# A change to a kernel

A Trainium2 kernel in raw Bass. Each change is traced through the code before it is run; then its result is given, and at the end why.

## The inputs

From the reference program:

~~~python
D_MODEL = 1024
BATCH = 1
SEQ = 128
DEPTH = 2
DEC_BATCH = 1
DEC_SEQ = 1024
PAST_LEN = 128
GRID_W = 64
MIX_W = D_MODEL
MLSTM_W = D_MODEL // 4
MLSTM_HEADS = 4
MLSTM_DH = MLSTM_W // MLSTM_HEADS
N_GATES = 4 * MLSTM_HEADS
CHUNK = 64
CONV_CH = D_MODEL // 4
CONV_WIDTH = 31
CONV_PAD = CONV_WIDTH // 2
MLA_W = D_MODEL // 2
MLA_HEADS = 8
MLA_V = MLA_W // MLA_HEADS
MLA_NOPE = 64
MLA_ROPE = 32
MLA_QK = MLA_NOPE + MLA_ROPE
Q_RANK = 256
KV_RANK = 128
Q_BLOCK = 128
ROPE_BASE = 10000.0
D_FF = (8 * D_MODEL + 3 * 256 - 1) // (3 * 256) * 256
EPS = 1e-6
IN_SIZES = (MLSTM_W, MLSTM_W, MLSTM_W, MLSTM_W, N_GATES, 2 * CONV_CH, Q_RANK, KV_RANK, MLA_ROPE)
IN_COLS = 4 * MLSTM_W + N_GATES + 2 * CONV_CH + Q_RANK + KV_RANK + MLA_ROPE
kernel_name = 'hybrid_mlstm_conv_mla_dit_step'
~~~

The reference program's inputs, by name, type and shape:

~~~text
x_prompt: float32 [1, 128, 1024]
x_sample: float32 [1, 1024, 1024]
cache_ckv: float32 [1, 2, 128, 128]
cache_krope: float32 [1, 2, 128, 32]
state_C: float32 [1, 2, 2, 4, 64, 64]
state_n: float32 [1, 2, 2, 4, 64]
state_m: float32 [1, 2, 2, 4]
c: float32 [1, 1024]
c_ctx: float32 [1024]
w_ada: float32 [2, 1024, 6144]
b_ada: float32 [2, 6144]
norm1_g: float32 [2, 1024]
w_in: float32 [2, 1024, 1968]
b_gates: float32 [2, 16]
mlstm_norm_g: float32 [2, 256]
conv_dw_w: float32 [2, 31, 256]
conv_dw_b: float32 [2, 256]
conv_ln_g: float32 [2, 256]
conv_ln_b: float32 [2, 256]
conv_pw_w: float32 [2, 256, 256]
mla_cq_g: float32 [2, 256]
mla_w_uq: float32 [2, 256, 768]
mla_ckv_g: float32 [2, 128]
mla_w_ukv: float32 [2, 128, 1024]
mla_qn_g: float32 [2, 96]
mla_kn_g: float32 [2, 96]
w_out: float32 [2, 1024, 1024]
norm2_g: float32 [2, 1024]
ffn_w_gu: float32 [2, 1024, 5632]
ffn_w_down: float32 [2, 2816, 1024]
~~~

## The kernel

This version passes the check below. Parts that the changes do not touch are left out, as marked.

~~~python
from contextlib import ExitStack
import concourse.bass as bass
import numpy as np
from concourse import mybir
F32 = mybir.dt.float32
F32R = mybir.dt.float32r
ACT = mybir.ActivationFunctionType
ALU = mybir.AluOpType
AX = mybir.AxisListType
P = 128
D_MODEL = 1024
SEQ = 128
DEC_SEQ = 1024
PAST = 128
DEPTH = 2
# ... lines 16 to 30 left out
EPS = 1e-6
NEG = -1e30
TOK = SEQ + DEC_SEQ
TILES = TOK // P
KC = D_MODEL // P
BLK = 384
NB = TOK // BLK
FC = D_FF // P
# ... lines 39 to 45 left out
V_BADA, V_N1, V_N2, V_MNG, V_DWB, V_LNG, V_LNB, V_CQG, V_CKVG, V_DW = 0, 48, 56, 64, 66, 68, 70, 72, 74, 75
# ... lines 47 to 52 left out
NVEC = V_KC + 1
# ... lines 54 to 58 left out
ADA_PE = 6
ADA_CUTS = (0, 7, 10)
LATE = 24
LAST = 48 - 16 - LATE
STRIDE = 4096
class Chain:
    def __init__(self, eng, sem, layer):
        self.eng, self.sem, self.base, self.n = eng, sem, layer * STRIDE, 0
    def inc(self, ins):
        self.n += 1
        ins.then_inc(self.sem, 1)
    def settle(self, back=0):
        self.eng.wait_ge(self.sem, self.base + (self.n - back))
# ... lines 72 to 74 left out
    def enter(self, i, size):
        self.outer, self.size = (self.base, self.n), size
        self.base, self.n = self.base + self.n + i * size, 0
    def leave(self, count):
        self.settle()
        if self.size > self.n:
            self.eng.sem_inc(self.sem, self.size - self.n)
        self.base, self.n = self.outer[0], self.outer[1] + count * self.size
    def end_layer(self):
        self.settle()
        assert self.n <= STRIDE, self.n
        if STRIDE > self.n:
            self.eng.sem_inc(self.sem, STRIDE - self.n)
class Signal:
    def __init__(self, sem, per_layer, first=0):
# ... lines 90 to 96 stand in the diff
        def sb(name, shape, dt=F32, where=ctx):
            return where.enter_context(nc.sbuf_tensor(name, shape, dt))
        cst = sb("cst", [P, C_ROPE])
# ... lines 100 to 106 stand in the diff
        krt = sb("krt", [P, KTILES, ROPE])
        normed = diag[0:32 * NB, :, :].rearrange("p t n -> p (t n)").rearrange("p (i n) -> p i n", n=BLK)
        mrow = sb("mrow", [DH, 4, TILES])
        wx = ExitStack()
        wada_p = sb("wada_p", [P, ADA_PE, KC, P], F32, wx)
        wada_v = sb("wada_v", [P, 16 - ADA_PE, D_MODEL], F32, wx)
# ... lines 113 to 128 left out
        wada_l = sb("wada_l", [P, 4, KC, P], F32, lx2)
# ... lines 130 to 146 left out
        wada_z = sb("wada_z", [P, 4, TOK], F32, zx)
        zx.close()
        z = sb("z", [P, 8, TOK])
# ... lines 150 to 155 stand in the diff
        w_raw = sb("w_raw", [P, 2, KC * P], F32, s2)
        w_hi = sb("w_hi", [P, 2, KC * P], F32R, s2)
        w_lo = sb("w_lo", [P, 2, KC * P], F32R, s2)
# ... lines 159 to 166 stand in the diff
        reset = sb("reset", [DH, TOK], F32, s4r)
        ra = sb("ra", [P, TOK], F32, s4r)
# ... lines 169 to 176 left out
        crow = sb("crow", [P, 2, D_MODEL], F32, cx)
# ... lines 178 to 213 left out
        s8 = ExitStack()
        f_raw = sb("f_raw", [P, 2, KC * P], F32, s8)
        gu_hi = sb("gu_hi", [P, 2, 2, KC, P], F32R, s8)
        gu_lo = sb("gu_lo", [P, 2, 2, KC, P], F32R, s8)
        g_hi = sb("g_hi", [P, 2, TOK], F32R, s8)
        g_lo = sb("g_lo", [P, 2, TOK], F32R, s8)
        d_hi = sb("d_hi", [P, 2, D_MODEL], F32R, s8)
# ... lines 221 to 226 stand in the diff
        def banks(b, n=NB):
            return ps[:, b:b + n, 0:BLK]
        def blocks(ap):
            return ap.rearrange("p (b n) -> p b n", n=BLK)
        def spread(ap, n):
            return ap.unsqueeze(len(ap.shape)).to_broadcast([*ap.shape, n])
        def sig(name, per, first=0):
            return Signal(ctx.enter_context(nc.semaphore(name)), per, first)
        NG = FC // 2
        const_in = sig("const_in", 0)
        cond_ok = sig("cond_ok", 0)
        vec_in = sig("vec_in", 16)
        crow_in = sig("crow_in", 16)
        crow_ok = sig("crow_ok", 1)
        ada1_in = sig("ada1_in", 16)
        ada1_vin = [sig(f"ada1_vin{i}", 16) for i in range(2)]
        ada1_used = sig("ada1_used", 1)
        ada2_in = [sig(f"ada2_in{i}", LATE // 4 * 16) for i in range(4)]
        ada2_used = sig("ada2_used", LATE)
        ada3_in = [sig(f"ada3_in{i}", LAST // 4 * 16) for i in range(4)]
        ada3_used = sig("ada3_used", LAST)
        mod_ok = sig("mod_ok", 1)
        sq_ok = sig("sq_ok", 2 * KC)
        sq_used = sig("sq_used", 2 * KC)
        rs_var = sig("rs_var", 4)
# ... lines 252 to 254 left out
        rs_rows = sig("rs_rows", 2)
# ... lines 256 to 259 left out
        w_in_ = [sig(f"w_in{i}", 12 * 16) for i in range(2)]
        w_hi_ok = sig("w_hi_ok", 24)
        w_lo_ok = sig("w_lo_ok", 24)
        w_used = sig("w_used", 24)
        z_free_a = sig("z_free_a", 14)
        z_free_d = sig("z_free_d", 10)
# ... lines 266 to 357 left out
        f_gu = sig("f_gu", 6 * NG, first=1)
        f_silu = sig("f_silu", 6 * NG)
        f_act = sig("f_act", 6 * NG, first=1)
# ... lines 361 to 366 stand in the diff
        A = nc.scalar.activation
        V = nc.vector
        MM = nc.tensor.matmul
# ... lines 370 to 380 left out
        def _(sp):
            sp.dma_start(cst[:, :], const[:, 0:C_ROPE]).then_inc(const_in.sem, 16)
# ... lines 383 to 398 stand in the diff
                def ada2(first, last):
# ... lines 400 to 419 stand in the diff
                sp.dma_start(cst_st[:, 1], c0[bass.ds(l, 1)].rearrange("a p d j n -> (a p) d j n")).then_inc(ml_c0.sem, 16)
                sp.wait_ge(cq_ok.sem, cq_ok.at(l, 2))
                sp.dma_start(o_ckv[bass.ds(l, 1)].rearrange("a p n -> (a p) n"), zc(Z_CKV)[:, 0:SEQ]).then_inc(ckv_out.sem, 16)
# ... lines 423 to 426 left out
                sp.dma_start(o_c[bass.ds(l, 1)].rearrange("a p d j n -> (a p) d j n"), cst_st[:, 0]).then_inc(st_out.sem, 16)
                sp.dma_start(o_m[bass.ds(l, 1), 0].rearrange("a p n -> (a p) n"), rb[DH:DH + 4, SEQ - 1:SEQ]).then_inc(st_out.sem, 16)
# ... lines 429 to 438 stand in the diff
                sp.dma_start(krt[:, TILES, :], ctx_kr[bass.ds(l, 1)].rearrange("a p n -> (a p) n")).then_inc(at_in.sem, 16)
                sp.dma_start(rope_in[:, :, :, :], const[:, C_ROPE:NCONST].rearrange("p (w t n) -> p w t n", w=2, n=ROPE)).then_inc(at_in.sem, 16)
                for h in range(2):
                    sp.dma_start(hw[:, h], whd[bass.ds(l, 1), h].rearrange("a p n -> (a p) n")).then_inc(hw_in[h].sem, 16)
# ... lines 443 to 449 left out
                for n in range(16, 24):
                    if n >= 18:
                        sp.wait_ge(w_hi_ok.sem, w_hi_ok.at(l, n - 1))
                        sp.wait_ge(w_lo_ok.sem, w_lo_ok.at(l, n - 1))
                    sp.dma_start(w_raw[:, n % 2], wout[bass.ds(l, 1), n - 16].rearrange("a p n -> (a p) n")) \
                        .then_inc(w_in_[n % 2].sem, 16)
# ... lines 456 to 463 left out
                def gu_src(f, part):
# ... lines 465 to 470 stand in the diff
                    for n in range(4):
                        ff(n % 2, f_hi_ok.at(l, g * 6 + (6 + n - 1)),
                           wgu[bass.ds(l, 1), bass.ds(g * 2 + (2 + n // 2), 1), :, n % 2].rearrange("a b p n -> (a b p) n"))
                for n in range(2):
                    ff(n, f_hi_ok.at(l, 6 * (NG - 1) + 4 + n - 1), wdn[bass.ds(l, 1), 2 * (NG - 1) + n].rearrange("a p n -> (a p) n"))
            sp.wait_ge(f_res.sem, f_res.at(DEPTH, 0))
            sp.dma_start(yout, x[:, :, :]).then_inc(y_out.sem, 16)
            sp.wait_ge(y_out.sem, 16)
            sp.wait_ge(ckv_out.sem, ckv_out.at(DEPTH, 0))
            sp.wait_ge(st_out.sem, st_out.at(DEPTH, 0))
            sp.wait_ge(spilled.sem, spilled.at(DEPTH, 0))
        @block.tensor
        def _(pe):
            for s in (f_dn, at_pv, f_gu):
                pe.sem_inc(s.sem, s.first)
# ... lines 486 to 492 stand in the diff
                        mm = MM(ps[32 * b:32 * b + 32, 6, 0:BLK], ones[:, 0:32], nsq[:, c % 2, b * BLK:(b + 1) * BLK],
                                start=(c == 0), stop=(c == KC - 1))
                    mm.then_inc(sq_used.sem, 1)
                def rows(which):
                    pe.wait_ge(rs_inv.sem, rs_inv.at(l, which + 1))
                    for b in range(NB):
                        mm = MM(ps[:, b, 0:BLK], ones[32 * b:32 * b + 1, :], normed[32 * b:32 * b + 1, 2, :], start=True, stop=True)
                    mm.then_inc(rs_row.sem, 1)
                def halves_ok(which, k):
                    s = alo_ok[k % 2]
                    pe.wait_ge(s.sem, s.at(l, which * KC // 2 + k // 2 + 1))
# ... lines 504 to 510 left out
                def chunk3(n):
                    pe.wait_ge(w_lo_ok.sem, w_lo_ok.at(l, n + 1))
                    if n in (3, 5):
                        pe.wait_ge(z_free_d.sem, z_free_d.at(l, n // 2))
                    elif n >= 18:
                        pe.wait_ge(z_free_d.sem, z_free_d.at(l, n - 15))
# ... lines 517 to 525 left out
                def modulation(bank, c, weights):
# ... lines 527 to 536 stand in the diff
                for k in range(KC):
# ... lines 538 to 638 left out
                for b in range(NB):
                    for c in range(2):
# ... lines 641 to 647 stand in the diff
                for c in range(2):
                    for t in range(TILES):
                        mm = MM(ps[:, 4, t:t + 1], cvsq[:, c, t * P:(t + 1) * P], ones[:, 0:1],
# ... lines 651 to 773 left out
                for u in range(UNITS):
# ... lines 775 to 781 stand in the diff
                        head(i * 2 + e, e, LATER, True, i + 1)
# ... lines 783 to 791 left out
                pe.wait_ge(z_free_d.sem, z_free_d.at(l, 10))
                rows(1)
                pe.wait_ge(rs_rows.sem, rs_rows.at(l, 2))
# ... lines 795 to 825 left out
                def group(g, v0):
                    for v in range(v0, 6):
                        unit(v, g)
                    unit(0, g + 1)
                    down(g)
# ... lines 831 to 845 left out
        def _(act):
            act.wait_ge(const_in.sem, 48)
# ... lines 848 to 859 stand in the diff
                def norm(which):
                    act.wait_ge(rs_var.sem, rs_var.at(l, (1, 4)[which]))
                    A(normed[:, 1, :], normed[:, 0, :], ACT.Sqrt).then_inc(rs_root.sem, 1)
                    act.wait_ge(rs_row.sem, rs_row.at(l, which + 1))
                    A(blocks(inv_rows[:, :]), banks(0), ACT.Copy).then_inc(rs_rows.sem, 1)
                def highs(which):
                    for c in range(KC):
                        act.wait_ge(nh_ok.sem, nh_ok.at(l, which * KC + c + 1))
                        if c % 2:
                            ins = A(a_hi[:, c, :], nt[:, 1, :], ACT.Copy)
                        else:
                            for s, part in REQUESTS:
                                ins = A(a_hi[:, c, part], nt[:, 0, part], ACT.Identity, bias=mod[:, 24 * which + c, s:s + 1])
                        ins.then_inc(ahi_ok.sem, 1)
                def w_high(n):
                    act.wait_ge(w_in_[n % 2].sem, w_in_[0].at(l, 16 * (n // 2 + 1)))
# ... lines 876 to 890 stand in the diff
                    if n < 4:
                        if n % 2 == 0:
                            act.wait_ge(w_used.sem, w_used.at(l, n + 1))
                            if n:
                                act.wait_ge(z_free_d.sem, z_free_d.at(l, 1))
                            A(blocks(sigb[:, :]), src, ACT.Sigmoid).then_inc(z_free_a.sem, 1)
                    else:
# ... lines 898 to 904 stand in the diff
                    if n + 2 < 16:
                        w_high(n + 2)
                    if n == 13:
# ... lines 908 to 914 left out
                        A(lf[:, :], ra[0:DH, :], ACT.Ln, bias=ones[0:DH, 0:1]).then_inc(ml_ln.sem, 1)
                act.wait_ge(w_used.sem, w_used.at(l, 16))
                act.wait_ge(z_free_a.sem, z_free_a.at(l, 14))
                A(lsq_b[:, :, :], z2[:, 0:2, :], ACT.Square).then_inc(c_sq.sem, 1)
                A(lsq_a[:, :], z2[:, 2, :], ACT.Square).then_inc(c_sq.sem, 1)
# ... lines 920 to 956 left out
                for c in range(2):
                    aa = A(csq[:, c, :], csq[:, c, :], ACT.Silu, bias=vecs[:, V_LNB + c:V_LNB + c + 1],
                           scale=vecs[:, V_LNG + c:V_LNG + c + 1])
# ... lines 960 to 1040 left out
                with act.Fori(0, H // 2 - 1) as i:
# ... lines 1042 to 1045 left out
                    own.leave(H // 2 - 1)
                head(H - 2, 0, H // 2 - 1, LATER, True, False)
# ... lines 1048 to 1053 stand in the diff
                    square(1, n - 16)
                act.wait_ge(w_used.sem, w_used.at(l, 24))
                def f_high(slot, count, dst, used_sem, used):
                    act.wait_ge(f_in[slot].sem, f_in[0].at(l, count))
                    if used_sem is not None:
                        act.wait_ge(used_sem.sem, used)
                    A(dst, f_raw[:, slot], ACT.Copy).then_inc(f_hi_ok.sem, 1)
                def silu(v, g):
# ... lines 1062 to 1064 left out
                    A(sg[:, v % 2, :], ps[:, 2 * (v % 2), 0:BLK], ACT.Silu).then_inc(f_silu.sem, 1)
                for n in range(2):
                    f_high(n, 16, gu_hi[:, 0, n], None, None)
                norm(1)
# ... lines 1069 to 1074 stand in the diff
                        f_high(n, 32 + g * 48 + 16, d_hi[:, n], f_dn, f_dn.at(l, g * 24))
                    silu(1, g)
                    silu(2, g)
                    for n in range(2):
                        f_high(n, 32 + g * 48 + 32, gu_hi[:, 0, n], f_gu, f_gu.at(l, g * 6 + 3))
                    for v in range(3, 6):
                        silu(v, g)
                    for n in range(2):
                        f_high(n, 32 + g * 48 + 48, gu_hi[:, 1, n], f_gu, f_gu.at(l, g * 6 + 6))
                    silu(0, g + 1)
# ... lines 1085 to 1093 left out
        def _(dve):
            for s in (f_res, at_y, f_act):
                dve.sem_inc(s.sem, s.first)
            dve.wait_ge(const_in.sem, 48)
# ... lines 1098 to 1103 stand in the diff
                    for s in range(2):
                        if own.n > 1:
# ... lines 1106 to 1113 stand in the diff
                        ins = TS(small[:, TILES * i:TILES * (i + 1)], sums, 1.0 / width, EPS, ALU.mult, ALU.add)
                    ins.then_inc(rs_var.sem, 1)
# ... lines 1116 to 1118 left out
                def diagonals(dst=diag, at=0):
                    return TT(dst[:, :, :], ident.unsqueeze(1).to_broadcast([P, TILES, P]), spread(small[:, 40 + at:40 + at + TILES], P), ALU.mult)
                row = flat[:, 0:TOK]
                def first_modulation(part):
# ... lines 1123 to 1143 stand in the diff
                            s = alo_ok[c % 2]
                            dve.wait_ge(s.sem, s.at(l, which * KC // 2 + c // 2))
                        for s, part in REQUESTS:
# ... lines 1147 to 1153 left out
                    for c in range(0, KC, 2):
                        normalised(c + 1)
                        dve.wait_ge(ahi_ok.sem, ahi_ok.at(l, which * KC + c + 1))
# ... lines 1157 to 1162 left out
                dve.wait_ge(f_res.sem, f_res.at(l, 0))
# ... lines 1164 to 1167 left out
                def late_modulation(first, last):
                    for m in range(first, last):
                        dve.wait_ge(ada2_in[m % 4].sem, ada2_in[m % 4].at(l, 16 * (m // 4 + 1)))
# ... lines 1171 to 1178 stand in the diff
                    TT(u[:, c, CONV_PAD:CONV_PAD + SEQ], ps[:, b0, 0:SEQ], sigb[:, 0:SEQ], ALU.mult)
# ... lines 1180 to 1187 stand in the diff
                        tap = vecs[:, V_DW + c * CONV_WIDTH + k:V_DW + c * CONV_WIDTH + k + 1]
                        if k == 0:
                            own.inc(TS(yc[:, c, 0:Y_LEN], u[:, c, 0:Y_LEN], tap, vecs[:, V_DWB + c:V_DWB + c + 1], ALU.mult, ALU.add))
# ... lines 1191 to 1193 left out
                        else:
                            own.settle()
# ... lines 1196 to 1201 stand in the diff
                V.memset(mrow[:, 0:2, :], 0.0)
                link(V.memset(rr[:, :], 0.0))
# ... lines 1204 to 1263 left out
                for i in range(TILES):
# ... lines 1265 to 1275 left out
                    for d, t in enumerate(tiles):
                        dve.wait_ge(ml_pv.sem, ml_pv.at(l, 2 * i + d + 1))
                        ds = slice(4 * d, 4 * d + 4)
# ... lines 1279 to 1371 left out
                def output(h, e, o):
# ... lines 1373 to 1378 left out
                    TT(ya[half, (e + o) % 2, 0:n], ps[0:DH, bank, 0:n], rec[0:DH, 0:n], ALU.mult).then_inc(at_y.sem, 1)
# ... lines 1380 to 1392 left out
                pointwise_low(0)
                split(0, 0)
# ... lines 1395 to 1403 stand in the diff
                    for e in range(2):
                        head(i * 2 + e, e, True, True)
# ... lines 1406 to 1409 left out
                def f_low(slot, count, dst, hi):
                    dve.wait_ge(f_hi_ok.sem, f_hi_ok.at(l, count))
                    TT(dst, f_raw[:, slot], hi.bitcast(F32), ALU.subtract).then_inc(f_lo_ok.sem, 1)
# ... lines 1413 to 1416 left out
                def residual(dst, bank0, gate, sem):
                    STT(dst[:, 0:SEQ], ps[:, bank0, 0:SEQ], gate[:, 0:1], dst[:, 0:SEQ], ALU.mult, ALU.add)
                    STT(dst[:, SEQ:BLK], ps[:, bank0, SEQ:BLK], gate[:, 1:2], dst[:, SEQ:BLK], ALU.mult, ALU.add)
                    STT(blocks(dst[:, BLK:TOK]), banks(bank0 + 1, 2), gate[:, 1:2], blocks(dst[:, BLK:TOK]),
                        ALU.mult, ALU.add).then_inc(sem, 1)
                for n in range(16, 24):
                    dve.wait_ge(w_used.sem, w_used.at(l, n + 1))
                    residual(x[:, n - 16, :], 3 * (n % 2), mod[:, n, :], z_free_d.sem)
                dve.wait_ge(z_free_d.sem, z_free_d.at(l, 10))
# ... lines 1426 to 1428 left out
                def product(v, g):
# ... lines 1430 to 1433 left out
                    TT(g_lo[:, f, b], at[:, v % 2, :], g_hi[:, f, b].bitcast(F32), ALU.subtract).then_inc(f_act.sem, 1)
                def fold(g):
                    for o in range(KC):
                        gate = mod[:, 40 + o, :]
                        for b in range(NB):
# ... lines 1439 to 1447 left out
                            ins.then_inc(f_res.sem, 1)
                for n in range(2, 4):
                    gu_low(n)
# ... lines 1451 to 1474 stand in the diff
                    product(v, NG - 1)
                fold(NG - 1)
                dve.wait_ge(f_res.sem, f_res.at(l + 1, 0))
                own.end_layer()
        @block.gpsimd
        def _(pool):
            pool.sem_inc(at_done.sem, at_done.first)
            G = nc.gpsimd
            for l in range(DEPTH):
                own = Chain(pool, pool_own, l)
                link = own.link
                def w_low(n):
                    pool.wait_ge(w_hi_ok.sem, w_hi_ok.at(l, n + 1))
                    G.tensor_tensor(w_lo[:, n % 2, :], w_raw[:, n % 2, :], w_hi[:, n % 2, :].bitcast(F32), ALU.subtract).then_inc(w_lo_ok.sem, 1)
                def low_halves(which):
# ... lines 1490 to 1500 stand in the diff
                    for d, t in enumerate((i, (TILES - i) % TILES)):
                        if i:
                            pool.wait_ge(ml_pv.sem, ml_pv.at(l, 2 * (i - 1) + d + 1))
                        G.tensor_tensor(kw[:, d], kt[:, t, :].rearrange("p (h d) -> p h d", h=HEADS_M),
                                        spread(cols[:, 1, t, 4 * d:4 * d + 4], DH), ALU.mult).then_inc(ml_kw.sem, 1)
                pool.wait_ge(at_in.sem, at_in.at(l, 48))
                for t0, tl, vg in ((0, TILES, V_QN), (TILES, KTILES, V_KN)):
# ... lines 1508 to 1511 left out
                    for b in range(2):
                        ins = G.tensor_tensor(pairs[0][:, :, :, b, :], pairs[1][:, :, :, b, :],
                                              gp[:, :, 1 - b, :].unsqueeze(1).to_broadcast([P, tl, 2, 8]), ALU.mult)
                ins.then_inc(at_tab.sem, 1)
                def first(h):
# ... lines 1517 to 1522 left out
                    for b in range(2):
                        ins = G.tensor_tensor(s_[:, :, :, b, :], x_[:, :, :, 1 - b, :], sines[:, :, :, b, :], ALU.mult)
# ... lines 1525 to 1533 left out
                def head(h, e, i0, i2):
# ... lines 1535 to 1540 left out
                    if isinstance(h, int) and h == H - 1:
# ... lines 1542 to 1544 left out
                        pool.wait_ge(w_lo_ok.sem, w_lo_ok.at(l, 18))
# ... lines 1546 to 1557 left out
                pool.wait_ge(at_done.sem, at_done.at(l, 3 * H))
# ... lines 1559 to 1564 stand in the diff
    cst[:, C_ID:C_ID + P] = np.eye(P)
# ... lines 1566 to 1591 left out
def kernel(**inputs):
# ... lines 1593 to 1596 left out
    L = DEPTH
    def fm(a):
        return a.T.reshape(-1, P, a.shape[0]).transpose(1, 0, 2)
    arr = {}
# ... lines 1601 to 1603 left out
    vec = np.zeros((L, P, NVEC), f32)
# ... lines 1605 to 1612 left out
    for part, col in gates.items():
# ... lines 1614 to 1618 left out
    for at, name in ((V_QC, "mla_qn_g"), (V_KC, "mla_kn_g")):
        vec[:, 0:NOPE, at], vec[:, NOPE:, at] = g[name][:, 0:NOPE], 1.0
    arr["vec"] = vec
    arr["const"], arr["mconst"] = constants()
    def tiles(w):
# ... lines 1624 to 1631 stand in the diff
        misc[:, :, part:part + 4] = w[:, :, 1024 + col:1028 + col]
# ... lines 1633 to 1636 left out
    arr["win"] = tiles(np.concatenate(cols, 2)).reshape(L, 16, P, KC * P)
    arr["wout"] = tiles(g["w_out"]).reshape(L, KC, P, KC * P)
# ... lines 1639 to 1649 left out
    arr = {k: np.ascontiguousarray(v) for k, v in arr.items()}
# ... lines 1651 to 1661 left out
    return tuple(np.ascontiguousarray(v) for v in (
        y[None, :SEQ], y[None, SEQ:], ckv, kr, cn[None, ..., :DH], cn[None, ..., DH], r["o_m"].reshape(1, L, 2, HEADS_M)))
~~~

## The check

Each version is built for the chip and then run in the instruction-level simulator with its race detector on. The run must end, and the outputs must be finite and agree with the reference within bounds. A version can fail by a data race, a semaphore race, a deadlock, NaN or inf, wrong values, a read of memory that it has not written, or a refusal by the build. The simulator fills memory that was never written with NaN and refuses most reads of bytes that still belong to an earlier tile.

## Change 1, to the kernel above

~~~diff
--- before.py
+++ after.py
@@ -90,7 +90,7 @@
         self.sem, self.per, self.first = sem, per_layer, first
     def at(self, layer, k):
         return layer * self.per + (k + self.first)
-def build(nc, xin, cvec, crow_d, vec, const, mconst, wada_a, wada_b, win, wout, wgu, wdn, pww, whd, ctx_ckv, ctx_kr,
+def build(nc, xin, cvec, crow_d, vec, const, mconst, wada_a, wada_b, wada_c, win, wout, wgu, wdn, pww, whd, ctx_ckv, ctx_kr,
           c0, yout, o_ckv, o_kr, o_c, o_m, spill):
     ctx = ExitStack()
     with ctx:
@@ -100,7 +100,7 @@
         ident, ones, eps = cst[:, C_ID:C_ID + P], cst[:, C_ONE:C_ONE + P], cst[:, C_EPS:C_EPS + 1]
         vecs = sb("vecs", [P, NVEC])
         cond = sb("cond", [P, KC, 2])
-        mod = sb("mod", [P, 48, 2])
+        mods = sb("mods", [P, DEPTH, 48, 2])
         gain = sb("gain", [P, 2, KC, 2])
         small = sb("small", [P, 64])
         diag = sb("diag", [P, TILES, P])
@@ -150,6 +150,7 @@
         x = z
         rest = ExitStack()
         z2 = sb("z2", [P, 4, TOK], F32, rest)
+        nsq, nt = z2[:, 0:2, :], z2[:, 2:4, :]
         def zc(c):
             return z[:, c, :] if c < 8 else z2[:, c - 8, :]
         s2 = ExitStack()
@@ -159,8 +160,6 @@
         mc = sb("mc", [P, M_RESET], F32, s2)
         sb("s2_at", [P, 2 * KC * P - M_RESET], F32, s2)
         s1 = ExitStack()
-        nsq = sb("nsq", [P, 2, TOK], F32, s1)
-        nt = sb("nt", [P, 2, TOK], F32, s1)
         inv_rows = sb("inv_rows", [P, TOK], F32, s1)
         s1.close()
         s4r = ExitStack()
@@ -221,6 +220,9 @@
         d_lo = sb("d_lo", [P, 2, D_MODEL], F32R, s8)
         sg = sb("sg", [P, 2, BLK], F32, s8)
         at = sb("at", [P, 2, BLK], F32, s8)
+        crow_f = sb("crow_f", [P, 2, D_MODEL], F32, s8)
+        dots = sb("dots", [P, D_MODEL], mybir.dt.bfloat16, s8)
+        wada_f = diag[:, 0:KC, :].rearrange("p t n -> p (t n)")
         s8.close()
         ps = ctx.enter_context(nc.psum_tensor("ps", [P, 8, 512], F32))
         flat = ps[:, :, :].rearrange("p b n -> p (b n)")
@@ -361,6 +363,10 @@
         f_dn = sig("f_dn", 24 * NG, first=1)
         f_res = sig("f_res", 24 * NG, first=1)
         y_out = sig("y_out", 0)
+        crow_f_in = sig("crow_f_in", 0)
+        crow_f_ok = sig("crow_f_ok", 0)
+        next_in = sig("next_in", 0)
+        next_used = sig("next_used", 0)
         act_own = ctx.enter_context(nc.semaphore("act_own"))
         dve_own = ctx.enter_context(nc.semaphore("dve_own"))
         pool_own = ctx.enter_context(nc.semaphore("pool_own"))
@@ -383,16 +389,21 @@
             sp.dma_start(cond[:, :, :], cvec).then_inc(const_in.sem, 16)
             sp.dma_start(x[:, :, :], xin).then_inc(const_in.sem, 16)
             for l in range(DEPTH):
+                def load_w_in(n):
+                    sp.dma_start(w_raw[:, n % 2], win[bass.ds(l, 1), n].rearrange("a p n -> (a p) n")) \
+                        .then_inc(w_in_[n % 2].sem, 16)
                 sp.wait_ge(f_gu.sem, f_gu.at(l, 0))
-                sp.dma_start(vecs[:, :], vec[bass.ds(l, 1)].rearrange("a p n -> (a p) n")).then_inc(vec_in.sem, 16)
-                for p in range(2):
-                    part = slice(ADA_CUTS[p], ADA_CUTS[p + 1])
-                    sp.dma_start(wada_v[:, part], wada_b[bass.ds(l, 1), :, part]
-                                 .rearrange("a p c n -> (a p) c n")).then_inc(ada1_vin[p].sem, 16)
-                    if p == 0:
-                        sp.wait_ge(f_res.sem, f_res.at(l, 0))
-                        sp.dma_start(crow[:, :, :], crow_d).then_inc(crow_in.sem, 16)
-                        sp.dma_start(wada_p[:, :, :, :], wada_a[bass.ds(l, 1), :, 0:ADA_PE].rearrange("a p c k n -> (a p) c k n")).then_inc(ada1_in.sem, 16)
+                if l == 0:
+                    sp.dma_start(vecs[:, :], vec[bass.ds(l, 1)].rearrange("a p n -> (a p) n")).then_inc(vec_in.sem, 16)
+                    for p in range(2):
+                        part = slice(ADA_CUTS[p], ADA_CUTS[p + 1])
+                        sp.dma_start(wada_v[:, part], wada_b[:, part]).then_inc(ada1_vin[p].sem, 16)
+                        if p == 0:
+                            sp.dma_start(crow[:, :, :], crow_d).then_inc(crow_in.sem, 16)
+                            sp.dma_start(wada_p[:, :, :, :], wada_a[:, 0:ADA_PE]).then_inc(ada1_in.sem, 16)
+                for n in range(2):
+                    load_w_in(n)
+                sp.wait_ge(f_res.sem, f_res.at(l, 0))
                 sp.wait_ge(const_in.sem, 48)
                 sp.dma_start(spill, x[:, :, :]).then_inc(spilled.sem, 32)
                 sp.dma_start(mc[:, :], mconst[:, 0:M_RESET]).then_inc(ml_in.sem, 16)
@@ -400,20 +411,18 @@
                     for m in range(first, last):
                         if m >= 4:
                             sp.wait_ge(ada2_used.sem, ada2_used.at(l, m - 3))
-                        sp.dma_start(wada_z[:, m % 4, 0:D_MODEL], wada_b[bass.ds(l, 1), :, 16 - ADA_PE + m].rearrange("a p n -> (a p) n")) \
+                        sp.dma_start(wada_z[:, m % 4, 0:D_MODEL], wada_b[:, 16 - ADA_PE + m]) \
                             .then_inc(ada2_in[m % 4].sem, 16)
-                for n in range(16):
-                    if n >= 2:
-                        sp.wait_ge(w_hi_ok.sem, w_hi_ok.at(l, n - 1))
-                        sp.wait_ge(w_lo_ok.sem, w_lo_ok.at(l, n - 1))
-                    sp.dma_start(w_raw[:, n % 2], win[bass.ds(l, 1), n].rearrange("a p n -> (a p) n")) \
-                        .then_inc(w_in_[n % 2].sem, 16)
+                ahead = {3: (0, 4), 5: (4, 9), 7: (9, 13), 8: (13, 17), 9: (17, 21), 10: (21, LATE)}
+                for n in range(2, 16):
+                    sp.wait_ge(w_hi_ok.sem, w_hi_ok.at(l, n - 1))
+                    sp.wait_ge(w_lo_ok.sem, w_lo_ok.at(l, n - 1))
+                    load_w_in(n)
                     if n == 3:
                         sp.wait_ge(nh_ok.sem, nh_ok.at(l, KC))
                         sp.wait_ge(spilled.sem, spilled.at(l, 32))
-                    if 3 <= n < 9:
-                        cuts = (0, 8, 12, 16, 20, 22, LATE)
-                        ada2(cuts[n - 3], cuts[n - 2])
+                    if l == 0 and n in ahead:
+                        ada2(*ahead[n])
                 sp.wait_ge(cv_y.sem, cv_y.at(l, 1))
                 sp.dma_start(reset[:, :], mconst[0:DH, M_RESET:NMC]).then_inc(ml_reset.sem, 16)
                 sp.wait_ge(w_used.sem, w_used.at(l, 16))
@@ -429,10 +438,10 @@
                 sp.dma_start(o_m[bass.ds(l, 1), 1].rearrange("a p n -> (a p) n"), rb[DH + 32:DH + 36, 0:1]).then_inc(st_out.sem, 16)
                 sp.wait_ge(ml_out.sem, ml_out.at(l, 2 * TILES))
                 sp.dma_start(pw[:, :, :, :], pww[bass.ds(l, 1)].rearrange("a p k o n -> (a p) k o n")).then_inc(pw_in.sem, 16)
-                for m in range(LAST):
+                for m in range(LAST if l == 0 else 0):
                     if m >= 4:
                         sp.wait_ge(ada3_used.sem, ada3_used.at(l, m - 3))
-                    sp.dma_start(wada_l[:, m % 4], wada_a[bass.ds(l, 1), :, ADA_PE + m].rearrange("a p k n -> (a p) k n")).then_inc(ada3_in[m % 4].sem, 16)
+                    sp.dma_start(wada_l[:, m % 4], wada_a[:, ADA_PE + m]).then_inc(ada3_in[m % 4].sem, 16)
                 sp.wait_ge(ml_done.sem, ml_done.at(l, 1))
                 sp.wait_ge(st_out.sem, st_out.at(l, 48))
                 sp.dma_start(ctxk[:, :], ctx_ckv[bass.ds(l, 1)].rearrange("a p n -> (a p) n")).then_inc(at_in.sem, 16)
@@ -465,6 +474,10 @@
                     return wgu[bass.ds(l, 1), f, :, part].rearrange("a p n -> (a p) n")
                 for n in range(4):
                     ff(n % 2, f_hi_ok.at(l, n - 1) if n >= 2 else None, gu_src(n // 2, n % 2))
+                if l + 1 < DEPTH:
+                    sp.wait_ge(z_free_d.sem, z_free_d.at(l, 10))
+                    sp.dma_start(vecs[:, :], vec[l + 1]).then_inc(vec_in.sem, 16)
+                    sp.dma_start(crow_f[:, :, :], crow_d).then_inc(crow_f_in.sem, 16)
                 with sp.Fori(0, NG - 1) as g:
                     for n in range(2):
                         ff(n, f_hi_ok.at(l, g * 6 + (4 + n - 1)), wdn[bass.ds(l, 1), bass.ds(g * 2 + n, 1)].rearrange("a b p n -> (a b p) n"))
@@ -486,7 +499,6 @@
             pe.wait_ge(const_in.sem, 48)
             pe.wait_ge(cond_ok.sem, 1)
             for l in range(DEPTH):
-                pe.wait_ge(f_res.sem, f_res.at(l, 0))
                 def sums(which, c):
                     pe.wait_ge(sq_ok.sem, sq_ok.at(l, which * KC + c + 1))
                     for b in range(NB):
@@ -527,10 +539,11 @@
                     for k in range(KC):
                         mm = MM(ps[:, bank, 2 * c:2 * c + 2], weights[:, k, :], cond[:, k, :], start=(k == 0), stop=(k == KC - 1))
                     return mm
-                pe.wait_ge(ada1_in.sem, ada1_in.at(l, 16))
-                for c in range(ADA_PE):
-                    mm = modulation(7, c, wada_p[:, c])
-                mm.then_inc(ada1_used.sem, 1)
+                if l == 0:
+                    pe.wait_ge(ada1_in.sem, ada1_in.at(l, 16))
+                    for c in range(ADA_PE):
+                        mm = modulation(7, c, wada_p[:, c])
+                    mm.then_inc(ada1_used.sem, 1)
                 rows(0)
                 pe.wait_ge(rs_rows.sem, rs_rows.at(l, 1))
                 pe.wait_ge(w_lo_ok.sem, w_lo_ok.at(l, 2))
@@ -641,7 +654,7 @@
                         mm = MM(ps[:, 5 + b, 0:BLK], ones, csq[:, c, b * BLK:(b + 1) * BLK], start=(c == 0), stop=(c == 1))
                 mm.then_inc(cv_sum.sem, 1)
                 def last_modulation(first, last):
-                    for m in range(first, last):
+                    for m in range(first, last) if l == 0 else ():
                         pe.wait_ge(ada3_in[m % 4].sem, ada3_in[m % 4].at(l, 16 * (m // 4 + 1)))
                         modulation(3, m, wada_l[:, m % 4]).then_inc(ada3_used.sem, 1)
                 pe.wait_ge(cv_sq.sem, cv_sq.at(l, 1))
@@ -775,7 +788,8 @@
                     max_unit(0, 0, u, True)
                 max_rows(0)
                 pe.wait_ge(cv_done.sem, cv_done.at(l, 2))
-                pe.wait_ge(mod_ok.sem, mod_ok.at(l, 1))
+                if l == 0:
+                    pe.wait_ge(mod_ok.sem, mod_ok.at(l, 1))
                 head(0, 0, FIRST, True, 1)
                 with pe.Fori(0, H // 2 - 1) as i:
                     for e in range(2):
@@ -848,12 +862,15 @@
             A(cond[:, :, :], cond[:, :, :], ACT.Silu).then_inc(cond_ok.sem, 1)
             for l in range(DEPTH):
                 own = Chain(act, act_own, l)
+                mod = mods[:, l]
                 def root(n, k):
                     act.wait_ge(rs_var.sem, rs_var.at(l, k))
                     A(small[:, 20:20 + n], small[:, 0:n], ACT.Sqrt).then_inc(rs_root.sem, 1)
                 def square(which, c):
                     if which:
                         act.wait_ge(z_free_d.sem, z_free_d.at(l, 2 + c + 1))
+                    else:
+                        act.wait_ge(f_res.sem, f_res.at(l, 3 * (c + 1) - 24 if l else 0))
                     if c >= 2:
                         act.wait_ge(sq_used.sem, sq_used.at(l, which * KC + c - 1))
                     A(nsq[:, c % 2, :], x[:, c, :], ACT.Square).then_inc(sq_ok.sem, 1)
@@ -876,15 +893,19 @@
                     if n >= 2:
                         act.wait_ge(w_used.sem, w_used.at(l, n - 1))
                     A(w_hi[:, n % 2, :], w_raw[:, n % 2, :], ACT.Copy).then_inc(w_hi_ok.sem, 1)
-                act.wait_ge(f_res.sem, f_res.at(l, 0))
+                if l:
+                    for n in range(2):
+                        w_high(n)
+                nc.scalar.preload_act_table(ACT.Sqrt)
                 for c in range(KC):
                     square(0, c)
-                    if c == 3:
+                    if c == 3 and l == 0:
                         act.wait_ge(crow_in.sem, crow_in.at(l, 16))
                         A(crow[:, :, :], crow[:, :, :], ACT.Silu).then_inc(crow_ok.sem, 1)
                 norm(0)
-                w_high(0)
-                w_high(1)
+                if l == 0:
+                    for n in range(2):
+                        w_high(n)
                 highs(0)
                 for n in range(16):
                     src = banks(3 * (n % 2))
@@ -898,7 +919,7 @@
                         act.wait_ge(w_used.sem, w_used.at(l, n + 1))
                         if n == 5:
                             act.wait_ge(spilled.sem, spilled.at(l, 32))
-                        if n == 9:
+                        if n == 9 and l == 0:
                             act.wait_ge(ada2_used.sem, ada2_used.at(l, LATE))
                         c = Z_MISC if n == 4 else n - 5
                         A(blocks(zc(c)), src, ACT.Copy, scale=SCALE_M if c < Z_K else 1.0).then_inc(z_free_a.sem, 1)
@@ -1048,6 +1069,7 @@
                 head(H - 1, 1, H // 2 - 1, FIRST, False, False, before=H // 2 - 1)
                 head(H - 1, 1, H // 2 - 1, LATER, False, False)
                 yhigh(H - 1, 1, H // 2 - 1, 2)
+                nc.scalar.preload_act_table(ACT.Sqrt)
                 for n in range(16, 24):
                     if n + 2 < 24:
                         w_high(n + 2)
@@ -1069,6 +1091,9 @@
                 for n in range(2):
                     f_high(n, 32, gu_hi[:, 1, n], None, None)
                 highs(1)
+                if l + 1 < DEPTH:
+                    act.wait_ge(crow_f_in.sem, 16)
+                    A(crow_f[:, :, :], crow_f[:, :, :], ACT.Silu).then_inc(crow_f_ok.sem, 1)
                 silu(0, 0)
                 def group(g):
                     for n in range(2):
@@ -1098,6 +1123,7 @@
             for l in range(DEPTH):
                 own = Chain(dve, dve_own, l)
                 link = own.link
+                mod = mods[:, l]
                 TT, TS, STT = V.tensor_tensor, V.tensor_scalar, V.scalar_tensor_tensor
                 dve.wait_ge(vec_in.sem, vec_in.at(l, 16))
                 def modulation(c, weights, scratch):
@@ -1106,8 +1132,8 @@
                             own.settle(1)
                         own.inc(V.tensor_tensor_reduce(scratch[s], weights, crow[:, s, :], 1.0, vecs[:, V_BADA + c:V_BADA + c + 1],
                                                        ALU.mult, ALU.add, mod[:, c, s:s + 1]))
-                def norm_gain(w, vn):
-                    scale = mod[:, 8 + 24 * w:16 + 24 * w, :]
+                def norm_gain(w, vn, of=l):
+                    scale = mods[:, of, 8 + 24 * w:16 + 24 * w, :]
                     link(STT(gain[:, w], scale, 1.0, spread(vecs[:, vn:vn + KC], 2), ALU.add, ALU.mult))
                 def root(k, *groups):
                     for i, (sums, width) in enumerate(groups):
@@ -1123,21 +1149,27 @@
                     dve.wait_ge(ada1_vin[part].sem, ada1_vin[part].at(l, 16))
                     for j in range(ADA_CUTS[part], ADA_CUTS[part + 1]):
                         modulation(ADA_PE + j, wada_v[:, j, :], (nt[:, 0, 0:D_MODEL], nt[:, 1, 0:D_MODEL]))
+                def w_low(n):
+                    dve.wait_ge(w_hi_ok.sem, w_hi_ok.at(l, n + 1))
+                    TT(w_lo[:, n % 2, :], w_raw[:, n % 2, :], w_hi[:, n % 2, :].bitcast(F32), ALU.subtract).then_inc(w_lo_ok.sem, 1)
                 def norm(which):
-                    if which == 0:
+                    if which == 0 and l == 0:
                         dve.wait_ge(crow_ok.sem, crow_ok.at(l, 1))
                         first_modulation(0)
                     dve.wait_ge(sq_used.sem, sq_used.at(l, (which + 1) * KC))
                     TS(normed[:, 0, :], ps[0:32 * NB, 6, 0:BLK], 1.0 / D_MODEL, EPS, ALU.mult, ALU.add).then_inc(rs_var.sem, 1)
                     dve.wait_ge(rs_root.sem, rs_root.at(l, (1, 4)[which]))
                     V.reciprocal(normed[:, 2, :], normed[:, 1, :]).then_inc(rs_inv.sem, 1)
-                    if which == 0:
+                    if which == 0 and l == 0:
                         dve.wait_ge(ada1_used.sem, ada1_used.at(l, 1))
                         first_modulation(1)
                         own.inc(TT(mod[:, 0:ADA_PE, :], ps[:, 7, 0:2 * ADA_PE].rearrange("p (j s) -> p j s", s=2),
                                    spread(vecs[:, V_BADA:V_BADA + ADA_PE], 2), ALU.add))
                         own.settle()
                         norm_gain(0, V_N1)
+                    if which == 0:
+                        w_low(0)
+                        w_low(1)
                     dve.wait_ge(rs_rows.sem, rs_rows.at(l, which + 1))
                     def normalised(c):
                         if c >= 2:
@@ -1171,8 +1203,7 @@
                         modulation(16 + m, wada_z[:, m % 4, 0:D_MODEL], (yc[:, 0, 0:D_MODEL], yc[:, 1, 0:D_MODEL]))
                         own.settle()
                         dve.sem_inc(ada2_used.sem, 1)
-                for c in range(2):
-                    late_modulation((0, 5)[c], (5, 16)[c])
+                def gated(c):
                     dve.wait_ge(w_used.sem, w_used.at(l, 2 * c + 2))
                     dve.wait_ge(z_free_a.sem, z_free_a.at(l, c + 1))
                     b0, at0 = 3, SEG + CONV_PAD
@@ -1180,8 +1211,23 @@
                     TT(u[:, c, at0:at0 + BLK - SEQ], ps[:, b0, SEQ:BLK], sigb[:, SEQ:BLK], ALU.mult)
                     TT(blocks(u[:, c, at0 + BLK - SEQ:at0 + DEC_SEQ]), banks(b0 + 1, 2), blocks(sigb[:, BLK:TOK]),
                        ALU.mult).then_inc(z_free_d.sem, 1)
-                late_modulation(16, LATE)
-                norm_gain(1, V_N2)
+                w_low(2)
+                w_low(3)
+                gated(0)
+                if l == 0:
+                    late_modulation(0, 2)
+                w_low(4)
+                if l == 0:
+                    late_modulation(2, 5)
+                w_low(5)
+                gated(1)
+                n = 6
+                if l == 0:
+                    for first in range(5, LATE, 4):
+                        late_modulation(first, min(first + 4, LATE))
+                        w_low(n)
+                        n += 1
+                    norm_gain(1, V_N2)
                 dve.wait_ge(z_free_d.sem, z_free_d.at(l, 2))
                 for k in range(CONV_WIDTH):
                     for c in range(2):
@@ -1196,6 +1242,9 @@
                             STT(csq[:, c, 0:SEQ], u[:, c, k:k + SEQ], tap, yc[:, c, 0:SEQ], ALU.mult, ALU.add)
                             ins = STT(csq[:, c, SEQ:TOK], u[:, c, SEG + k:SEG + k + DEC_SEQ], tap, yc[:, c, SEG:SEG + DEC_SEQ],
                                       ALU.mult, ALU.add)
+                    if k % 3 == 2 and n < 16:
+                        w_low(n)
+                        n += 1
                 ins.then_inc(cv_y.sem, 1)
                 dve.wait_ge(ml_reset.sem, ml_reset.at(l, 16))
                 dve.wait_ge(ml_ln.sem, ml_ln.at(l, 1))
@@ -1395,9 +1444,10 @@
                 pointwise_low(1)
                 max_rows(0, 0, True)
                 low_rows(0, 0)
-                dve.wait_ge(ada3_used.sem, ada3_used.at(l, LAST))
-                TT(mod[:, 48 - LAST:48, :], ps[:, 3, 0:2 * LAST].rearrange("p (j s) -> p j s", s=2),
-                   spread(vecs[:, V_BADA + 48 - LAST:V_BADA + 48], 2), ALU.add).then_inc(mod_ok.sem, 1)
+                if l == 0:
+                    dve.wait_ge(ada3_used.sem, ada3_used.at(l, LAST))
+                    TT(mod[:, 48 - LAST:48, :], ps[:, 3, 0:2 * LAST].rearrange("p (j s) -> p j s", s=2),
+                       spread(vecs[:, V_BADA + 48 - LAST:V_BADA + 48], 2), ALU.add).then_inc(mod_ok.sem, 1)
                 split(1, 1)
                 with dve.Fori(0, H // 2 - 1) as i:
                     own.enter(i, 32)
@@ -1451,24 +1501,49 @@
                 for s in alo_ok:
                     dve.wait_ge(s.sem, s.at(l, KC))
                 product(0, 0)
-                def group(g):
+                def next_modulation(m):
+                    if m >= 48:
+                        return
+                    if m == 0:
+                        dve.wait_ge(vec_in.sem, vec_in.at(l + 1, 16))
+                        dve.wait_ge(crow_f_ok.sem, 1)
+                    dve.wait_ge(next_in.sem, 16 * (m + 1))
+                    for s in range(2):
+                        own.settle()
+                        own.inc(V.tensor_tensor_reduce(dots[:, :], wada_f, crow_f[:, s, :], 1.0, vecs[:, V_BADA + m:V_BADA + m + 1],
+                                                       ALU.mult, ALU.add, mods[:, l + 1, m, s:s + 1]))
+                    own.settle()
+                    dve.sem_inc(next_used.sem, 1)
+                def group(g, ahead=None):
                     for n in range(2):
                         f_low(n, 4 + g * 6 + n + 1, d_lo[:, n], d_hi[:, n])
                     product(1, g)
+                    if ahead is not None:
+                        next_modulation(ahead)
                     product(2, g)
                     for n in range(2):
                         f_low(n, 6 + g * 6 + n + 1, gu_lo[:, 0, n].rearrange("p k n -> p (k n)"), gu_hi[:, 0, n].rearrange("p k n -> p (k n)"))
                     for v in range(3, 6):
                         product(v, g)
+                        if ahead is not None:
+                            next_modulation(ahead + v - 2)
                     for n in range(2):
                         f_low(n, 8 + g * 6 + n + 1, gu_lo[:, 1, n].rearrange("p k n -> p (k n)"), gu_hi[:, 1, n].rearrange("p k n -> p (k n)"))
                     fold(g)
                     product(0, g + 1)
-                group(0)
-                with dve.Fori(0, NG - 2) as g:
-                    own.enter(g, 16)
-                    group(g + 1)
-                    own.leave(NG - 2)
+                    if ahead is not None:
+                        next_modulation(ahead + 4)
+                if l + 1 < DEPTH:
+                    for g in range(NG - 1):
+                        group(g, 5 * g)
+                    norm_gain(0, V_N1, l + 1)
+                    norm_gain(1, V_N2, l + 1)
+                else:
+                    group(0)
+                    with dve.Fori(0, NG - 2) as g:
+                        own.enter(g, 16)
+                        group(g + 1)
+                        own.leave(NG - 2)
                 for n in range(2):
                     f_low(n, 4 + (NG - 1) * 6 + n + 1, d_lo[:, n], d_hi[:, n])
                 for v in range(1, 6):
@@ -1490,11 +1565,7 @@
                     for c in range(1, KC, 2):
                         pool.wait_ge(ahi_ok.sem, ahi_ok.at(l, which * KC + c + 1))
                         G.tensor_tensor(a_lo[:, c, :], nt[:, 1, :], a_hi[:, c, :].bitcast(F32), ALU.subtract).then_inc(alo_ok[1].sem, 1)
-                w_low(0)
-                w_low(1)
                 low_halves(0)
-                for n in range(2, 16):
-                    w_low(n)
                 pool.wait_ge(ml_cols.sem, ml_cols.at(l, 1))
                 pool.wait_ge(ml_kv_a.sem, ml_kv_a.at(l, TILES))
                 for i in range(TILES):
@@ -1559,6 +1630,12 @@
                 for n in range(18, 24):
                     w_low(n)
                 low_halves(1)
+                if l + 1 < DEPTH:
+                    pool.wait_ge(rs_rows.sem, rs_rows.at(l, 2))
+                    for m in range(48):
+                        if m:
+                            pool.wait_ge(next_used.sem, m)
+                        pool.dma_start(wada_f, wada_c[:, m]).then_inc(next_in.sem, 16)
                 own.end_layer()
 def constants():
     cst = np.zeros((P, NCONST), np.float32)
@@ -1624,8 +1701,9 @@
         n = w.shape[2] // P
         return w.reshape(L, -1, P, n, P).transpose(0, 3, 2, 1, 4)
     wa = tiles(g["w_ada"])
-    arr["wada_a"] = np.concatenate([wa[:, 0:ADA_PE], wa[:, 48 - LAST:]], 1).transpose(0, 2, 1, 3, 4)
-    arr["wada_b"] = g["w_ada"][:, :, ADA_PE * P:(48 - LAST) * P].reshape(L, D_MODEL, -1, P).transpose(0, 3, 2, 1)
+    arr["wada_a"] = np.concatenate([wa[0, 0:ADA_PE], wa[0, 48 - LAST:]], 0).transpose(1, 0, 2, 3)
+    by_row = g["w_ada"].reshape(L, D_MODEL, -1, P).transpose(0, 3, 2, 1)
+    arr["wada_b"], arr["wada_c"] = by_row[0, :, ADA_PE:48 - LAST], by_row[1]
     w = g["w_in"]
     misc = np.zeros((L, D_MODEL, P), f32)
     for part, col in gates.items():
~~~

### Trace

1. Hunks in order.
- `build` gains `wada_c`. `mod` becomes `mods[P, 2, 48, 2]`.
- `nsq, nt` leave stack `s1` and become views of `z2`, so `inv_rows` moves down.
- `s8` gains `crow_f` (8192 bytes) and `dots` (bf16). `wada_f` views `diag`. Semaphores `crow_f_in`, `crow_f_ok`, `next_in`, `next_used` are added.
- SP: layer 0 alone loads vecs, crow and modulation weights at its start. `load_w_in(0..1)` moves ahead of the `f_res` wait. `ahead` re-cuts ada2. `vecs` and `crow_f` are fetched during the FFN.
- PE: the opening `f_res` wait goes, and modulation runs in layer 0 only.
- ACT: `square(0, c)` waits on single `f_res` counts, `w_high` is early in layer 1, and two Sqrt table preloads are added.
- DVE: takes `w_low(0..15)` from Pool and computes layer 1's 48 modulation columns inside the FFN.
- Pool: streams `wada_c`. Host arrays change to match.

2. Next-layer modulation counts. `D_FF` = 8959 // 768 * 256 = 2816, so FC = 22 and NG = 11. `for g in range(NG - 1): group(g, 5 * g)` gives 10 groups with m = 5g..5g+4, that is 0..49, and `if m >= 48: return` leaves 48. Pool sends m after `pool.wait_ge(next_used.sem, m)`. DVE waits `16 * (m + 1)` and increments after `own.settle()`. One DMA is in flight at a time, so 16 more means that one has landed, as the Trainium skill's DMA page requires of a shared semaphore. This handshake closes.

3. Does `wada_f` overwrite `normed`? `normed` is partitions 0..95 of `diag`; `wada_f` is columns 0..1023 of it. Pool first waits `rs_rows.at(l, 2)`, which ACT raises after `rs_row`, which PE raises after reading `normed[.., 2, :]`. The reads are finished. Layer 1 rewrites `normed` on DVE after its last settled reduction. No clash.

4. `vecs` reload. SP waits `z_free_d.at(l, 10)`, after all eight residuals. The printed reads of vecs (conv taps, V_LNG, V_N2) come before that, and DVE waits `vec_in.at(l + 1, 16)` at m = 0. For `crow_f`, ACT waits 16 and DVE waits `crow_f_ok`. Each operand has its writer.

5. Moved `w_low` on DVE. 0 and 1 run in `norm(0)`, 2 to 5 around `gated`. In layer 0, `range(5, 24, 4)` gives five more (6..10), and the tap loop offers ten places (k = 2, 5, .., 29) for 11..15. In layer 1, 6..15 need exactly ten. All 16 are issued. `w_hi_ok` for n follows `w_used` n-1, which also frees that slot of `w_lo`.

6. Early start of layer 1. `square(0, c)` waits `f_res.at(1, 3 * (c + 1) - 24)`: c = 0 asks for 21 short of the layer's end, and c = 7 for all. `f_res` counts 24 per fold, three blocks per chunk, so chunk c of x is final. `w_raw` loads only after `f_gu.at(l, 0)`.

7. Where do `nsq` and `nt` now lie against `s8`? Lines 178 to 213, which place `s8`, are not printed, so space must decide. `s8` in bytes: f_raw 8192, gu_hi 16384, gu_lo 16384, g_hi 9216, g_lo 9216, d_hi 8192, d_lo 8192, sg 3072, at 3072 = 81920. With crow_f 8192 and dots 2048 it is 92160.
 With it must live x in `z` (36864) and `a_hi`, `a_lo`: eight chunks of 1152 fp32 each, 73728 together. Permanent: cst at least 1028, vecs at least 548, cond 64, mods 768, gain 128, small 256, diag 4608, krt 1280, mrow 144, about 8824.
 Without `z2` that is 211576. With `z2` (18432) kept it is 230008.

8. The Trainium skill's SBUF page gives 224 KiB active per partition (229376) and about 208 KiB (212992) after the descriptor scratch. 230008 passes both. Even the earlier version, 230008 - 10240 - 384 = 219384 with `z2` kept, passes 212992. So `rest` must be closed before `s8`, and `s8` starts where `z2` starts. The bf16 `dots` agrees: fp32 would give 213624. The base is inferred, not read.

9. Offsets from that base: f_raw 0..8192, gu_hi 8192..24576, gu_lo 24576..40960. `nsq` is now 0..9216 and `nt` 9216..18432. Previously they stood above `s2` (18432 + 32768 = 51200), at 51200..69632, clear of all three. Layer start is safe, since these bytes are free after `f_gu`. Is `norm(1)` safe?

10. ACT order at `norm(1)`: `square(1, n - 16)` into `nsq`, then `f_high(n, 16, gu_hi[:, 0, n], ...)` filling 8192..16384, `norm(1)`, `f_high(n, 32, gu_hi[:, 1, n], None, None)` filling 16384..24576, then `highs(1)` reading `nt`. Meanwhile DVE, released by `rs_rows.at(l, 2)`, runs `normalised(0)` and `normalised(1)`, which write `nt[:, 0]` (9216..13824) and `nt[:, 1]` (13824..18432).
 `nt[:, 0]` destroys gu_hi slot 0 before PE uses it. `nt[:, 1]` meets ACT's write of `gu_hi[:, 1, 0]` (16384..20480): both follow `rs_rows`, and the `None` arguments give that write no wait against DVE. These accesses are unordered.
 The f_raw DMAs also share bytes with `nsq`. Their full waits are partly unprinted, but the diff adds none for the new alias.

11. Does the moved `inv_rows` matter? It becomes 51200..55808, inside g_lo. DVE reads it in `normalised`, and waits for both `alo_ok` at `(l, KC)` before its own `product(0, 0)` writes g_lo. That place is harmless.

12. Weighing. The semaphore counts of the new pipeline hold. The aliasing of `nsq`/`nt` with f_raw and gu_hi in `norm(1)` is the fault expected: an unordered write pair would be reported, with corrupted weights behind it. Were `z2` kept below `s8`, the space total would break the build instead. The unprinted stack lines leave some doubt. A data race is the forecast.

Verdict before the run: it fails with a data race (chance of passing: 27 in 100).

### Result

The version failed with a data race.

~~~text
RaceCondition: Single-core race (core 0)
WRITE(f_raw) without proper synchronization with prior op READ(z2) which is PE instruction #3377, but this WRITE is only synchronized with PE instructions through #3376. The current op is SDMA packets on HWDGE queue of SP (qSPDynamicHW) engines 0,1,2,3,4,5,6,7,8,9,10,11,12,13,14,15 (#87 on engine 0).
Prior Instruction I-3993 :  PE Matmult wait:S[sq_ok]>=11 out=[dt.float32@ps_set+3072:[[4096, 32], [1, 384]]] in=[dt.float32@z2_set:[[4608, 128], [1, 384]], dt.float32@cst_set+128:[[257, 128], [1, 32]]] start_tensor_calc=False stop_tensor_calc=False tile_size=(128, 32) tile_position=(0, 0) 
Current Instruction I-239 :  SP DMACopy out=[dt.float32@f_raw_set:[[2048, 128], [1, 1024]]] in=[dt.float32@wgu_set:[[2048, 128], [1, 1024]]] queue=qSPDynamicHW mode=Copy oob_is_err=True cce_op=AluOpType.bypass single_packet=False ant_dge_precooked=True  update:S[f_in0]+=16
~~~

## Trying a fix

Step 10: `sq_ok` >= 11 is `sums(1, 2)` in layer 0, reading `nsq` slot 0 in `z2`, against `f_raw`. Pass 1 needs its former buffers. Likely the same slip: without PE's opening `f_res` wait, `sums(0, 0)` reuses bank 6 before the last folds; that wait returns.

~~~diff
--- before.py
+++ after.py
@@ -161,4 +161,6 @@
         sb("s2_at", [P, 2 * KC * P - M_RESET], F32, s2)
         s1 = ExitStack()
+        nsqs = (nsq, sb("nsq", [P, 2, TOK], F32, s1))
+        nts = (nt, sb("nt", [P, 2, TOK], F32, s1))
         inv_rows = sb("inv_rows", [P, TOK], F32, s1)
         s1.close()
@@ -500,8 +502,9 @@
             pe.wait_ge(cond_ok.sem, 1)
             for l in range(DEPTH):
+                pe.wait_ge(f_res.sem, f_res.at(l, 0))
                 def sums(which, c):
                     pe.wait_ge(sq_ok.sem, sq_ok.at(l, which * KC + c + 1))
                     for b in range(NB):
-                        mm = MM(ps[32 * b:32 * b + 32, 6, 0:BLK], ones[:, 0:32], nsq[:, c % 2, b * BLK:(b + 1) * BLK],
+                        mm = MM(ps[32 * b:32 * b + 32, 6, 0:BLK], ones[:, 0:32], nsqs[which][:, c % 2, b * BLK:(b + 1) * BLK],
                                 start=(c == 0), stop=(c == KC - 1))
                     mm.then_inc(sq_used.sem, 1)
@@ -874,5 +877,5 @@
                     if c >= 2:
                         act.wait_ge(sq_used.sem, sq_used.at(l, which * KC + c - 1))
-                    A(nsq[:, c % 2, :], x[:, c, :], ACT.Square).then_inc(sq_ok.sem, 1)
+                    A(nsqs[which][:, c % 2, :], x[:, c, :], ACT.Square).then_inc(sq_ok.sem, 1)
                 def norm(which):
                     act.wait_ge(rs_var.sem, rs_var.at(l, (1, 4)[which]))
@@ -881,4 +884,5 @@
                     A(blocks(inv_rows[:, :]), banks(0), ACT.Copy).then_inc(rs_rows.sem, 1)
                 def highs(which):
+                    nt = nts[which]
                     for c in range(KC):
                         act.wait_ge(nh_ok.sem, nh_ok.at(l, which * KC + c + 1))
@@ -1154,4 +1158,5 @@
                     TT(w_lo[:, n % 2, :], w_raw[:, n % 2, :], w_hi[:, n % 2, :].bitcast(F32), ALU.subtract).then_inc(w_lo_ok.sem, 1)
                 def norm(which):
+                    nt = nts[which]
                     if which == 0 and l == 0:
                         dve.wait_ge(crow_ok.sem, crow_ok.at(l, 1))
@@ -1563,4 +1568,5 @@
                     G.tensor_tensor(w_lo[:, n % 2, :], w_raw[:, n % 2, :], w_hi[:, n % 2, :].bitcast(F32), ALU.subtract).then_inc(w_lo_ok.sem, 1)
                 def low_halves(which):
+                    nt = nts[which]
                     for c in range(1, KC, 2):
                         pool.wait_ge(ahi_ok.sem, ahi_ok.at(l, which * KC + c + 1))
~~~

Pass 1 regains the buffers with which the kernel passed, clear of `f_raw` and `gu_hi`. Pass 0 keeps `z2`, so early squares in layer 1 avoid `g_lo` and `d_hi`. `s1` returns to its former size, so space should hold. The PE wait cannot close a cycle, since the folds need no square; the first two squares still run ahead of it. The main risk is an unprinted order around `crow_f`, `dots` or the moved `w_low`, hidden until now. Chance of passing: 72 in 100.

The patched version passed the check.

The run confirms that separate buffers for the second norm, with the PE wait, pass; the patched version was not run on a chip. The buffers cure the reported overlap. The wait guesses at left-out `down` lines and was not tested alone, so a bank 6 race is unproven. It gives up overlap: layer 1's sums, and squares 2 to 7 behind `sq_used`, follow all folds.

## Why change 1 failed

The deciding rule comes from the message: a DMA write into bytes that PE reads must be ordered after that read, by a wait or by a chain of waits. What gates that DMA is only partly printed. Before the change, separate buffers in `s1`, behind `s2`, kept these bytes apart, so no such wait was needed.

A chip could be harmed too: the Trainium skill's overview calls unsynced concurrent access to the same memory a real hazard. Weights could enter the sum of squares, or later squares could overwrite weights.

The trace in hindsight. Steps 7 to 9 decided it: the inferred base puts `nsq` and `nt` over `f_raw` and `gu_hi`. Step 10 led with `nt` against `gu_hi` and named the reported pair only in its closing sentences. The result settles the guessed overlay of `z2` by `f_raw`. The `nt`/`gu_hi` pair was not reported; in the patched version the second norm's `nt` lies, by the same inferred base, past both `gu_hi` and `gu_lo`.

The byte sums recount: 92160, 211576, 230008, 51200. Step 6 checked x but not PSUM bank 6 after PE's opening `f_res` wait went. The patched version restores that wait; no run shows whether bank 6 raced without it.

To carry over. When scratch buffers become views of another tensor, lay out in bytes every later stack reusing that region, and check each use of the scratch, here the second norm as well as the first, against prefetch DMAs and early writes there.
